# A change to a kernel

A Trainium2 kernel in raw Bass. Each change is traced through the code before it is run; then its result is given, and at the end why.

## The inputs

From the reference program:

~~~python
D_MODEL = 1024
BATCH = 1
SEQ = 256
DEPTH = 1
N_Q_HEADS = 16
N_KV_HEADS = 2
HEAD_DIM = 64
Q_PER_KV = N_Q_HEADS // N_KV_HEADS
WINDOW = 128
BLOCK = 128
ROPE_THETA = 500000.0
ROPE_DIM = HEAD_DIM // 4
ATTN_W = N_Q_HEADS * HEAD_DIM
KV_W = N_KV_HEADS * HEAD_DIM
CONV_CH = D_MODEL
CONV_WIDTH = 31
D_FF = 2816
PLE_DIM = 256
EPS = 1e-6
NEG_INF = -1e30
SPLIT_SIZES = (ATTN_W, KV_W, KV_W, 2 * CONV_CH, 2 * D_MODEL)
D_IN = sum(SPLIT_SIZES)
N_MOD = 9
GLA_HEADS = 4
GLA_DK = D_MODEL // 2
GLA_DV = D_MODEL
GLA_HK = GLA_DK // GLA_HEADS
GLA_HV = GLA_DV // GLA_HEADS
GLA_RANK = 16
GLA_TAU = 16.0
GLA_CHUNK = 64
FOX_HEADS = 16
FOX_HD = D_MODEL // FOX_HEADS
FOX_W = FOX_HEADS * FOX_HD
Q_BLOCK = 128
SPLITS = (GLA_DK, GLA_DK, GLA_DV, GLA_RANK, GLA_DV, FOX_W, FOX_W, FOX_W, FOX_HEADS, D_MODEL, D_MODEL)
IN_COLS = 2 * GLA_DK + 2 * GLA_DV + GLA_RANK + 3 * FOX_W + FOX_HEADS + 2 * D_MODEL
_drawn_inputs = setup_inputs
def setup_inputs(seed=0):
    out = dict(first_inputs(seed))
    for name, value in second_inputs(seed + 1).items():
        if name != "x":
            out[name + "_2"] = value
    return out
def setup_inputs(seed=0):
    import zlib
    import numpy as np
    out = dict(_drawn_inputs(seed))
    spreads = {}
    factors = {'mix_norm': 2.753,
     'q_norm': 8.0,
     'k_norm': 8.0,
     'sinks': 32.934,
     'dw_b': 4.133,
     'conv_ln_g': 3.019,
     'conv_ln_b': 8.0,
     'ffn2_norm': 3.12,
     'ple_gate_norm': 42.515,
     'g_post_2': 12.546,
     'b_a_2': 6.257,
     'b_f_2': 64.0,
     'g_gla_2': 29.6,
     'ple_norm': 6.191,
     'w_pb_2': 4.959}
    for name, (base, spread) in spreads.items():
        noise = np.random.default_rng([zlib.crc32(name.encode()), seed]).standard_normal(out[name].shape)
        drawn = base * np.exp(spread * noise) if base else spread * noise
        out[name] = __import__('jax').numpy.asarray(drawn.astype(out[name].dtype))
    for name, factor in factors.items():
        out[name] = (out[name] * factor).astype(out[name].dtype)
    return out
~~~

## The kernel

This version passes the check below. Parts that the changes do not touch are left out, as marked.

~~~python
from contextlib import ExitStack
import concourse.bass as bass
from concourse import mybir
F32 = mybir.dt.float32
F32R = mybir.dt.float32r
BF16 = mybir.dt.bfloat16
I32 = mybir.dt.int32
ALU = mybir.AluOpType
ACT = mybir.ActivationFunctionType
AX = mybir.AxisListType.X
P = 128
S = 256
T = S // P
D = 1024
# ... lines 15 to 20 left out
RING = 8
LEAD = 2
EPS = 1e-6
# ... lines 24 to 26 left out
HD = 64
GH = 4
GDK = 128
GDV = 256
# ... lines 31 to 62 left out
def two_blocks(nc, A, consts, out):
    ctx = ExitStack()
    with ctx:
# ... lines 66 to 75 left out
        def keep(name, shape, dt=F32):
            return place(name, shape, dt)[0]
        raw, RAW0, e = place("raw", [P, RING, UNIT])
        w_lo, _, _ = place("w_lo", [P, RING, UNIT], F32R, RAW0)
        w_hi = keep("w_hi", [P, RING, UNIT], F32R)
        x = keep("x", [P, T, D])
        a_hi = keep("a_hi", [P, KC, S], F32R)
        a_lo = keep("a_lo", [P, KC, S], F32R)
        b_hi, B0, _ = place("b_hi", [P, KC, S], F32R)
        b_lo = keep("b_lo", [P, KC, S], F32R)
        m_hi, _, _ = place("m_hi", [P, D], F32R, B0)
        m_lo, _, _ = place("m_lo", [P, D], F32R, B0 + 8192)
        GT, GT0, _ = place("GT", [P, 3, D])
        const = keep("const", [P, C_GLA])
        onesr = keep("onesr", [P, P], F32R)
        identb = keep("identb", [P, P], BF16)
        maskD = keep("maskD", [P, P], BF16)
        maskWD = keep("maskWD", [P, 2 * P], BF16)
        par = keep("par", [P, KC, NROW])
        csil = keep("csil", [P, KC])
        gain0 = keep("gain0", [P, KC])
        modA = keep("modA", [P, 3, KC])
        modB = keep("modB", [P, 3, KC])
        gq = keep("gq", [P, HD])
        gk = keep("gk", [P, HD])
        sinkb = keep("sinkb", [P, NH])
        bfb = keep("bfb", [P, NH])
        baT = keep("baT", [P, GH])
        wa2 = keep("wa2", [16, 512])
        ss = keep("ss", [P, 2])
        rstd = keep("rstd", [P, 2])
        pss = keep("pss", [P, 2])
        prs = keep("prs", [P, 2])
        rt = keep("rt", [P, 3, 36])
# ... lines 110 to 115 stand in the diff
        ARENA2 = at[0]
        ada = keep("ada", [P, 3, D])
        acc_m = keep("acc_m", [P, 2, D])
        brow = keep("brow", [1, D])
# ... lines 120 to 123 left out
        h, _, _ = place("h", [P, T, D], F32, HB)
# ... lines 125 to 127 left out
        prow, _, e = place("prow", [NROW, D], F32, ARENA)
# ... lines 129 to 133 left out
        qkv, Q0, e = place("qkv", [P, T, 1280], F32, e)
        gates, _, e = place("gates", [P, T, 2 * D], F32, e)
# ... lines 136 to 139 left out
        lnb, _, e = place("lnb", [P, 2, S], F32, e)
        lnt, _, _ = place("lnt", [P, 3, S], F32, B0)
        qsq, _, e = place("qsq", [P, T, 18, HD], F32, B0)
# ... lines 143 to 147 left out
        kdup, _, e = place("kdup", [P, T, 2, 2, HD], F32, e)
# ... lines 149 to 165 left out
        ga_ss, _, e = place("ga_ss", [P, 5, 8], F32, e)
# ... lines 167 to 171 left out
        ya, _, e = place("ya", [P, GH, S], F32, e)
        la, _, e = place("la", [P, GH, S], F32, e)
# ... lines 174 to 176 left out
        qd, _, e = place("qd", [P, GH * S], F32, e)
# ... lines 178 to 184 left out
        oat, _, e = place("oat", [P, T, D], F32, e)
        ps = ctx.enter_context(nc.psum_tensor("ps", [P, 8, 512], F32))
# ... lines 187 to 195 left out
        def sem(name):
            if name not in sems:
                sems[name] = ctx.enter_context(nc.semaphore(name))
            return sems[name]
        units = []
        MIX = [("conv", 0), ("conv", 1), ("qkv", 0), ("qkv", 1), ("qkv", 2), ("conv", 2), ("conv", 3)]
# ... lines 202 to 207 stand in the diff
            for i in range(0, KC, 2):
                if c1 is None:
# ... lines 210 to 213 left out
        def row_units(W):
            v = W.rearrange("(c p) n -> p c n", p=P)
            first = len(units)
            for i in range(W.shape[0] // P):
                units.append(([v[:, i:i + 1, :]], 1, D))
# ... lines 219 to 227 left out
        for kind, j in MIX:
            if kind == "conv":
                cols_units(w_in, CA + j * HALF, 512, CB + j * HALF)
            elif kind == "qkv":
# ... lines 232 to 252 left out
        count = [0] * RING
        need = []
        for u in range(NU):
            count[u % RING] += 16 * len(units[u][0])
            need.append(count[u % RING])
# ... lines 258 to 266 left out
        NORM = {"f0": 0, "mix": 1, "f1": 2, "gate": 3, "f2": 4, "mix2": 5, "f3": 6}
        TURN = {"f0": 0, "mix": 1, "att": 2, "merge": 3, "f1": 4, "gate": 5, "f2": 6, "mix2": 7, "oa": 8, "att2": 9, "merge2": 10, "f3": 11}
        ONE_ROW = ["dw_b", "conv_ln_g", "conv_ln_b", "mix_norm", "ffn2_norm", "ple_gate_norm", "c_2"]
        MADE = {"merge": 0, "f2": 1, "mix2": 2, "oa": 3, "merge2": 4, "f3": 5}
        FOLDED = ["f0", "mix", "f1", "gate"]
        SCALE_ROW = {"mix": ("mix_norm", 0), "f1": ("ffn2_norm", 0), "gate": ("ple_gate_norm", 0)}
        def gain(key, c):
            if key == "f0":
                return gain0[:, c:c + 1]
            r = ROW[SCALE_ROW[key]]
# ... lines 277 to 282 stand in the diff
        POOL_CH = [0, 4]
        VECT_CH = [2, 6]
# ... lines 285 to 306 left out
        def _(sp):
            def load_unit(u):
# ... lines 309 to 311 left out
                dst = raw[:, u % RING, 0:nk * n].rearrange("p (c n) -> p c n", c=nk)
                if len(src) == 1:
                    sp.dma_start(dst, src[0]).then_inc(landed[u % RING], 16)
                else:
                    sp.dma_start(dst[:, :, 0:n // 2], src[0]).then_inc(landed[u % RING], 16)
                    sp.dma_start(dst[:, :, n // 2:n], src[1]).then_inc(landed[u % RING], 16)
# ... lines 318 to 329 left out
        def _(pool):
            w_ada = A["w_ada_2"][0].rearrange("(c p) n -> c p n", p=P)
            def load_ada(i0, i1):
                for i in range(i0, i1):
# ... lines 334 to 336 left out
                    pool.dma_start(ada[:, i % 3, :], w_ada[k, :, m * D:(m + 1) * D]).then_inc(sem(f"ada_landed{i % 3}"), 16)
            def load_brow(g):
# ... lines 339 to 341 left out
                pool.dma_start(brow[:, :], A["b_ada_2"][0:1, m * D:(m + 1) * D]).then_inc(sem("brow_landed"), 16)
# ... lines 343 to 350 left out
            for dst, src in ((gq, "q_norm"), (gk, "k_norm"), (sinkb, "sinks"), (bfb, "b_f_2")):
                pool.dma_start(dst[:, :], A[src][0].partition_broadcast(P)).then_inc(sem("small_landed"), 16)
# ... lines 353 to 361 left out
            for g in range(2):
                c = POOL_CH[g]
                for k in range(1, TAPS):
# ... lines 365 to 368 left out
                    pool.tensor_tensor(y[:, c:c + 2, :], y[:, c:c + 2, :], prod[:, j % 2, :, :], ALU.add).then_inc(sem("pool_step"), 1)
# ... lines 370 to 380 left out
        def _(act):
            def hi_part(u):
                _, nk, n = units[u]
# ... lines 384 to 389 stand in the diff
                    if q == 0:
                        for i in range(XQ):
# ... lines 392 to 396 left out
                    act.activation(junk[:, t, :], x[:, t, :], ACT.Square, accum_out=ss[:, t:t + 1]).then_inc(sem("ss_ready"), 1)
            def turned_hi(key, hi=a_hi, units_between=False, cs=range(KC)):
                k = TURN[key]
                for c in cs:
# ... lines 401 to 405 left out
                    if key in FOLDED:
                        i = act.activation(hi[:, c, :], src, ACT.Copy, scale=gain(key, c))
                    elif key in MODS:
                        g = MODS[key]
                        i = act.activation(hi[:, c, :], src, ACT.Identity, scale=modA[:, g, c:c + 1], bias=modB[:, g, c:c + 1])
# ... lines 411 to 413 left out
            def post_squares(key, junk, end=None):
                for t in range(T):
                    if end is not None and t == 0:
                        act.wait_ge(sem("first_tile"), POST[key] + 1)
                    elif end is not None:
                        act.wait_ge(used, end)
                    act.activation(junk[:, t, :], wide(t), ACT.Square, accum_out=pss[:, t:t + 1]).then_inc(sem("pss_ready"), 1)
            def ffn_part(f):
                up, dn = ffn[f]
                for j in range(UPB):
                    w.to(up + 4 * j + 6)
                    if j == 0 and f < 2:
                        act.wait_ge(sem("rstd_ready"), NORM[FFN[f]] + 1)
                    if j == 0 and f == 0:
                        act.wait_ge(sem("par_ready"), 1)
                        act.activation(csil[:, :], par[:, :, ROW[("c_2", 0)]], ACT.Silu).then_inc(sem("csil_ready"), 1)
# ... lines 430 to 433 left out
                    for t in range(T):
                        if j >= 2:
                            act.wait_ge(sem("hid_ready"), f * UPB + j - 1)
                        act.activation(sg[:, j % 2, t, :], acc(t, j % 2)[:, 0:HALF], ACT.Silu,
# ... lines 438 to 443 stand in the diff
                    act.activation(m_hi[:, :], acc_m[:, (3 * f + 2) % 2, :], ACT.Copy).then_inc(sem("gate_hi"), 1)
                w.to(dn + FC + 3)
# ... lines 446 to 449 left out
            def weigh2(i):
# ... lines 451 to 458 left out
                for q in range(nh):
                    act.activation(pr2[:, i % 2, q * L:(q + 1) * L], ps[:, 4, q * L:(q + 1) * L], ACT.Exp, bias=s[:, 1, q:q + 1],
# ... lines 461 to 470 left out
            def products(n, limit=2 * TAP2):
                for i in range(made[0], min(made[0] + n, limit)):
# ... lines 473 to 480 left out
                    else:
# ... lines 482 to 484 left out
                        ins = act.activation(prod[:, j % 2, half, :], src, ACT.Copy, scale=par[:, c, k:k + 1])
                    ins.then_inc(sem("conv_product"), 1)
                made[0] = max(made[0], min(made[0] + n, limit))
            def weigh(i):
# ... lines 489 to 498 left out
                for q in range(nh):
                    act.activation(pr[:, i % 2, q * L:(q + 1) * L], ps[:, 4, q * L:(q + 1) * L], ACT.Exp, bias=s[:, 1, q:q + 1],
                                   scale=qs[:, n, h0 + q:h0 + q + 1], accum_out=s[:, 2, q:q + 1]).then_inc(sem("a1_exp"), 1)
                act.wait_ge(sem("a1_sink"), i + 1)
                act.activation(s[:, 3, 0:nh], s[:, 4, 0:nh], ACT.Exp).then_inc(sem("a1_exp"), 1)
# ... lines 504 to 514 left out
            turned_hi("f0", units_between=True)
            w.to(4)
            norm_squares("f0", h)
# ... lines 518 to 529 stand in the diff
                    act.activation(uT[:, 2 * j:2 * j + 2, TAPS - 1:], ps[:, 4 + j % 2, :].rearrange("p (c n) -> p c n", c=2),
                                   ACT.Copy).then_inc(sem("uT_ready"), 1)
                if A0 - 3 <= slot <= A0:
                    c = slot - A0 + 3
                    act.wait_ge(sem("q_turned"), c + 1)
                    act.activation(qT[:, 2 * c:2 * c + 2, :].rearrange("p c n -> p (c n)"), ps[:, Q_BANKS[c], :], ACT.Copy)\
                       .then_inc(sem("qT_ready"), 1)
                if 0 <= a < NG:
# ... lines 538 to 543 stand in the diff
                act.wait_ge(used, M1 + slot + 1)
                if p == 0:
                    act.wait_ge(sem("rstd_ready"), NORM["mix"] + 1)
                for t in range(T):
                    r = rstd[:, t:t + 1]
                    if kind == "conv":
                        if j >= 2:
                            act.wait_ge(sem("cub_ready"), j - 1)
                        act.activation(csg[:, j % 2, t, :], acc(t, p % 2)[:, HALF:], ACT.Sigmoid, scale=r).then_inc(sem("csg_ready"), 1)
                    elif kind == "qkv":
                        n = 512 if j < 2 else 256
                        act.activation(qkv[:, t, 512 * j:512 * j + n], acc(t, p % 2)[:, 0:n], ACT.Copy, scale=r).then_inc(sem("mix_evac"), 1)
                    else:
                        act.activation(gates[:, t, 512 * j:512 * j + 512], acc(t, p % 2), ACT.Copy, scale=r).then_inc(sem("mix_evac"), 1)
# ... lines 558 to 561 left out
                products(6)
            products(2 * TAP2)
            for half in range(2):
# ... lines 565 to 575 stand in the diff
                g, b = ROW[("conv_ln_g", 0)], ROW[("conv_ln_b", 0)]
                act.activation(cf[:, c, :], y[:, c, :], ACT.Silu, scale=par[:, c, g:g + 1], bias=par[:, c, b:b + 1]).then_inc(sem("cf_ready"), 1)
# ... lines 578 to 593 left out
            act.wait_ge(sem("rstd_ready"), NORM["gate"] + 1)
            w.to(u_pg + KC + 2)
            act.activation(st[:, 0, 0, 0:T], rstd[:, :], ACT.Sigmoid)
            w.to(u_pg + KC + 3)
            for t in range(T):
                if t == 0:
                    act.wait_ge(sem("first_tile"), 1)
# ... lines 601 to 613 stand in the diff
                    act.wait_ge(sem("alow_turned"), 1)
                    act.activation(alT[:, :], ps[0:16, 6, 0:S], ACT.Copy).then_inc(sem("alT_ready"), 1)
                    act.wait_ge(sem("nf_ready"), 1)
                    act.activation(lf[:, 1, :, :], lf[:, 1, :, :], ACT.Exp).then_inc(sem("act_step"), 1)
                    act.wait_ge(sem("act_step"), 1)
                    act.activation(lf[:, 1, :, :], lf[:, 1, :, :], ACT.Ln, bias=1.0).then_inc(sem("lnf_ready"), 1)
                if b in (2, 3):
                    act.wait_ge(sem("z_turned"), b - 1)
                    dst = (qa if b == 2 else ka)[:, :, :].rearrange("p h n -> p (h n)")
                    act.activation(dst, ps[:, 4:6, :].rearrange("p b n -> p (b n)"), ACT.Copy).then_inc(sem("qka_ready"), 1)
                if b == 3:
                    act.wait_ge(sem("na_ready"), 1)
                    act.activation(la[:, :, :], la[:, :, :], ACT.Exp).then_inc(sem("act_step"), 1)
                    act.wait_ge(sem("act_step"), 2)
                    act.activation(la[:, :, :], la[:, :, :], ACT.Ln, bias=1.0).then_inc(sem("lna_ready"), 1)
                if 8 <= b <= 11:
                    act.wait_ge(sem("z_turned"), b - 5)
                    dst = qb if b < 10 else kb
                    for i in range(2):
                        h0 = 8 * (b % 2) + 2 * i
                        act.activation(dst[:, h0:h0 + 2, :].rearrange("p h n -> p (h n)"), ps[0:AUG, 4 + i, :], ACT.Copy)\
                           .then_inc(sem("qkb_act"), 1)
            w.to(M2 + 4)
            for b in range(13):
                u1 = u_mix2[b + 1]
                if b >= 5:
                    w.to(u1 + 1)
                    act.wait_ge(sem("diff_ready"), b - 4)
                    act.activation(dd[:, :, :], dd[:, :, :], ACT.Exp, scale=1.0 / 16.0).then_inc(sem("decay_ready"), 1)
# ... lines 643 to 646 left out
                for t in range(T):
# ... lines 648 to 650 left out
                    elif b in (1, 2):
                        if b == 2:
                            act.wait_ge(sem("z_turned"), 1)
                        i = act.activation(zt[:, t, :], src, ACT.Copy, scale=GDK ** -0.5 if b == 1 else 1.0)
                    elif b in (3, 4):
                        i = act.activation(va[:, t, 512 * (b - 3):512 * (b - 2)], src, ACT.Copy)
                    elif b in (5, 6):
                        i = act.activation(ra[:, t, 512 * (b - 5):512 * (b - 4)], src, ACT.Silu)
                    elif b in (7, 8, 9, 10):
                        act.wait_ge(sem("z_turned"), b - 5)
                        i = act.activation(aug[:, t, :, 0:HD], src.rearrange("p (h d) -> p h d", d=HD), ACT.Copy,
                                           scale=HD ** -0.5 if b < 9 else 1.0)
# ... lines 663 to 673 stand in the diff
                for t in range(T):
                    act.activation(gates2[:, t, 512 * b:512 * b + 512], acc(t, b % 2), ACT.Copy).then_inc(sem("gates2_evac"), 1)
# ... lines 676 to 690 left out
            for half in range(2):
                for t in range(T):
# ... lines 693 to 707 stand in the diff
                _, nk, n = units[u]
                dve.wait_ge(hi_ready, u + 1)
# ... lines 710 to 713 left out
            def then(ins):
                steps[0] += 1
                ins.then_inc(sem("dve_step"), 1)
                dve.wait_ge(sem("dve_step"), steps[0])
            def rsqrt(dst, src, scale, tmp, signal=None, count=0):
                v, a = tmp[0], tmp[1]
                then(dve.tensor_scalar(v, src, scale, EPS, ALU.mult, ALU.add))
                then(dve.tensor_scalar(dst.bitcast(I32), v.bitcast(I32), -0.5, 1597463007.0, ALU.mult, ALU.add))
                for n in range(3):
                    then(dve.tensor_tensor(a, dst, dst, ALU.mult))
                    then(dve.scalar_tensor_tensor(a, a, -0.5, v, ALU.mult, ALU.mult))
                    i = dve.scalar_tensor_tensor(dst, a, 1.5, dst, ALU.add, ALU.mult)
                    if n == 2 and signal is not None:
                        i.then_inc(signal, 1)
# ... lines 728 to 733 stand in the diff
                row_scales(key)
                for n in range(2):
                    for t in range(T):
                        c = slice(512 * n, 512 * (n + 1))
                        dve.tensor_scalar(h[:, t, c], x[:, t, c], rstd[:, t:t + 1], None, ALU.mult).then_inc(sem("h_ready"), 1)
            def folded_norm(key):
                turned_lo(key)
                row_scales(key)
# ... lines 742 to 748 stand in the diff
                        c = slice(512 * n, 512 * (n + 1))
                        dve.scalar_tensor_tensor(x[:, t, c], acc(t, n), factor, x[:, t, c], ALU.mult, ALU.add).then_inc(sem("x_ready"), 1)
            def turned_lo(key, hi=a_hi, lo=a_lo, units_between=False, cs=range(KC)):
                k = TURN[key]
                for c in cs:
# ... lines 754 to 760 left out
                    elif key in MODS:
                        g = MODS[key]
                        then(dve.tensor_scalar(shifted(c), src, modA[:, g, c:c + 1], modB[:, g, c:c + 1], ALU.mult, ALU.add))
# ... lines 764 to 805 left out
            def hidden_lo(f, j):
                dve.wait_ge(sem("hid_hi_ready"), f * UPB + j + 1)
                dst, hf = (b[:, 2 * j:2 * j + 2, :].rearrange("p c n -> p (c n)") for b in (hid_lo, hid_hi))
                dve.tensor_tensor(dst, ps[:, 4 + j % 2, :], hf.bitcast(F32), ALU.subtract).then_inc(sem("hid_lo_ready"), 1)
            def ada_products(i0, n):
                for i in range(i0, i0 + n):
# ... lines 812 to 819 left out
                    else:
                        dve.wait_ge(sem("ada_used"), i)
                        ins = dve.scalar_tensor_tensor(acc_m[:, m % 2, :], ada[:, i % 3, :], csil[:, k:k + 1], acc_m[:, m % 2, :],
                                                       ALU.mult, ALU.add)
                    ins.then_inc(sem("ada_used"), 1)
                    if m % 3 == 2 and k == KC - 1:
# ... lines 826 to 828 left out
                        dve.tensor_tensor(acc_m[0:1, m % 2, :], acc_m[0:1, m % 2, :], brow[:, :], ALU.add).then_inc(sem("brow_used"), 1)
# ... lines 830 to 832 left out
            def take_mods(key, j):
                for m in MOD_AT.get((key, j), ()):
                    dve.wait_ge(sem("mod_summed"), m + 1)
                    g, kind = m // 3, m % 3
                    if kind == 0:
                        i = dve.tensor_tensor(modB[:, g, :], ps[:, 6, 0:KC], par[:, :, ROW[("b_ada_2", m)]], ALU.add)
                    elif kind == 1:
                        r = ROW[("g_pre_2", g)]
                        then(dve.tensor_tensor(modA[:, g, :], ps[:, 6, 0:KC], par[:, :, ROW[("b_ada_2", m)]], ALU.add))
                        i = dve.scalar_tensor_tensor(modA[:, g, :], modA[:, g, :], 1.0, par[:, :, r], ALU.add, ALU.mult)
# ... lines 843 to 848 left out
            def add_post(key):
                n = POST[key]
                g = GT[:, MODS[key], :]
# ... lines 852 to 858 stand in the diff
                dve.wait_ge(sem("post_made"), 2 * n)
                dve.tensor_tensor(x[:, 1, :], x[:, 1, :], h[:, 1, :], ALU.add).then_inc(sem("x_ready"), 2)
                dve.wait_ge(sem("x_ready"), x_count[key])
            x_count = {"f2": 20, "mix2": 24, "f3": 28}
            def heaviest2(i):
# ... lines 864 to 868 left out
                then(dve.tensor_reduce(s[:, 0, 0:nh], src, AX, ALU.max))
                dve.tensor_scalar(s[:, 1, 0:nh], s[:, 0, 0:nh], -1.0, None, ALU.mult).then_inc(sem("a2_bias"), 1)
            def take_values2(i):
# ... lines 872 to 874 left out
                then(dve.reciprocal(s[:, 5, 0:nh], s[:, 2, 0:nh]))
                dve.wait_ge(sem("a2_values"), i + 1)
                dst = oat[:, n, h0 * HD:(h0 + nh) * HD].rearrange("p (h d) -> p h d", d=HD)
                src = ps[:, 5, 0:nh * HD].rearrange("p (h d) -> p h d", d=HD)
                dve.tensor_tensor(dst, src, s[:, 5, 0:nh].unsqueeze(2).to_broadcast([P, nh, HD]), ALU.mult).then_inc(sem("a2_evict"), 1)
            def heaviest(i):
# ... lines 881 to 887 left out
                then(dve.tensor_reduce(s[:, 0, 0:nh], src, AX, ALU.max))
                then(dve.tensor_tensor(s[:, 0, 0:nh], s[:, 0, 0:nh], nqs[:, n, h0:h0 + nh], ALU.mult))
                dve.tensor_tensor(s[:, 1, 0:nh], s[:, 0, 0:nh], nsink[:, h0:h0 + nh], ALU.min).then_inc(sem("a1_bias"), 1)
                dve.wait_ge(sem("a1_bias"), i + 1)
                dve.tensor_tensor(s[:, 4, 0:nh], sinkb[:, h0:h0 + nh], s[:, 1, 0:nh], ALU.add).then_inc(sem("a1_sink"), 1)
            def take_values(i):
# ... lines 894 to 899 left out
                dst = qkv[:, n, h0 * HD:(h0 + nh) * HD].rearrange("p (h d) -> p h d", d=HD)
                src = ps[:, 5, 0:nh * HD].rearrange("p (h d) -> p h d", d=HD)
                dve.tensor_tensor(dst, src, s[:, 5, 0:nh].unsqueeze(2).to_broadcast([P, nh, HD]), ALU.mult).then_inc(sem("a1_evict"), 1)
            tapped = [0]
            def conv(n, limit=2 * TAP2):
                for i in range(tapped[0], min(tapped[0] + n, limit)):
# ... lines 906 to 913 left out
                    if k == 0:
                        r = ROW[("dw_b", 0)]
                        ins = dve.tensor_scalar(part, src, par[:, c, 0:1], par[:, c, r:r + 1], ALU.mult, ALU.add)
                    else:
                        dve.wait_ge(sem("conv_step"), i - 1)
                        ins = dve.scalar_tensor_tensor(y[:, c, :] if k == TAPS - 1 else part, src, par[:, c, k:k + 1], part, ALU.mult, ALU.add)
                    ins.then_inc(sem("conv_step"), 1)
                tapped[0] = max(tapped[0], min(tapped[0] + n, limit))
            def gate_product(buf, part, done, t):
                dve.tensor_tensor(buf[:, t, part * D:(part + 1) * D], wide(t), buf[:, t, part * D:(part + 1) * D], ALU.mult)\
                   .then_inc(sem(done), 1)
            def merge(buf, done):
                for n in range(2):
                    a, b = slice(512 * n, 512 * (n + 1)), slice(D + 512 * n, D + 512 * (n + 1))
                    for t in range(T):
                        dve.tensor_tensor(buf[:, t, b], behind(t)[:, a], buf[:, t, b], ALU.mult).then_inc(sem(done), 1)
                    for t in range(T):
                        dve.wait_ge(sem(done), 2 * n + t + 1)
                        dve.tensor_tensor(buf[:, t, a], buf[:, t, a], buf[:, t, b], ALU.add).then_inc(sem("h_ready"), 1)
            dve.wait_ge(sem("gain0_turned"), 1)
            dve.tensor_copy(gain0[:, :], ps[:, 1, 0:KC]).then_inc(sem("gain0_ready"), 1)
            dve.wait_ge(sem("gain0_ready"), 1)
# ... lines 936 to 941 stand in the diff
            dve.tensor_copy(maskD[:, :], const[:, C_D:C_D + P]).then_inc(sem("mask_ready"), 1)
            dve.tensor_copy(maskWD[:, 0:P], const[:, C_W:C_W + P]).then_inc(sem("mask_ready"), 1)
# ... lines 944 to 948 left out
            folded_norm("mix")
            dve.memset(uT[:, :, 0:TAPS - 1], 0.0).then_inc(sem("uT_ready"), 1)
# ... lines 951 to 964 stand in the diff
                    r = rs36[:, 18 * t:18 * t + NH]
                    dve.tensor_scalar(qs[:, t, :], r, HD ** -0.5, None, ALU.mult).then_inc(sem("qs_ready"), 1)
                    dve.tensor_scalar(nqs[:, t, :], r, -HD ** -0.5, None, ALU.mult).then_inc(sem("qs_ready"), 1)
                    kn = zt_[:, NH:, :]
                    then(dve.tensor_tensor(kn, kn, rs36[:, 18 * t + NH:18 * t + 18].unsqueeze(2).to_broadcast([P, 2, HD]), ALU.mult))
                    dve.tensor_tensor(zt_[:, 0:NH, :], zt_[:, 0:NH, :], gq[:, :].unsqueeze(1).to_broadcast([P, NH, HD]), ALU.mult)
                    then(dve.tensor_tensor(kn, kn, gk[:, :].unsqueeze(1).to_broadcast([P, 2, HD]), ALU.mult))
                elif part == 4:
# ... lines 973 to 978 left out
                    then(i)
                else:
                    for t in range(T):
                        dve.tensor_tensor(z[:, t, :, 0:8], rope[:, t, 0, :, :], rope[:, t, 1, :, :], ALU.subtract)
                        i = dve.tensor_tensor(z[:, t, :, 8:16], rope[:, t, 2, :, :], rope[:, t, 3, :, :], ALU.add)
                    then(i)
                    for t in range(T):
                        for g in range(2):
                            dve.tensor_copy(kdup[:, t, g, :, :], z[:, t, NH + g, :].unsqueeze(1).to_broadcast([P, 2, HD])).then_inc(sem("qk_ready"), 1)
                    dve.memset(kTz[:, :, :, :], 0.0).then_inc(sem("kTz_cleared"), 1)
            for slot in range(NMIX):
                p, i = slot // 4, slot % 4
                a = slot - A0
                if 0 <= a < NG:
                    heaviest(a)
                w.to(M1 + slot + 4)
                if 1 <= a <= NG:
                    take_values(a - 1)
                if Q1 <= slot < Q1 + 6:
                    shape_heads(slot - Q1)
                if i == 1:
                    take_mods("mix", p)
                if slot == A0 - 3:
                    dve.wait_ge(sem("k_turned"), 1)
                    dve.wait_ge(sem("kTz_cleared"), 1)
                    for g in range(2):
                        for half in range(2):
                            r = slice(half * HD, (half + 1) * HD)
                            dve.tensor_copy(kTz[r, g, half, :], ps[r, K_BANK, g * S:(g + 1) * S]).then_inc(sem("kT_ready"), 1)
                if slot > 10 and not Q1 <= slot < Q1 + 6:
                    conv(3 if slot < Q1 else 4, TAP2 if slot <= 30 else 2 * TAP2)
                if i == 3 and MIX[p][0] == "conv":
                    j = MIX[p][1]
                    for t in range(T):
# ... lines 1013 to 1015 left out
                        ins = dve.scalar_tensor_tensor(cub[:, j % 2, t, :], acc(t, p % 2)[:, 0:HALF], rstd[:, t:t + 1],
# ... lines 1017 to 1025 left out
            dve.wait_ge(sem("y_summed"), 1)
            then(dve.tensor_scalar(lnb[:, 0, :], ps[:, 6, 0:S], 1.0 / D, None, ALU.mult))
            for c in range(0, KC, 2):
                v = y[:, c:c + 2, :]
# ... lines 1030 to 1036 stand in the diff
            scaled(0)
            for c in range(0, KC, 2):
                if c + 2 < KC:
# ... lines 1040 to 1069 left out
            dve.wait_ge(sem("pss_ready"), 2)
            dve.wait_ge(sem("grow_landed"), 16)
            rsqrt(prs[:, :], pss[:, :], 1.0 / D, small(rt))
            for t in range(T):
                dve.scalar_tensor_tensor(emb[:, t, :], wide(t), prs[:, t:t + 1], grow[:, :], ALU.mult, ALU.mult).then_inc(sem("emb_ready"), 1)
            w.to(u_pg + KC + 3)
            dve.wait_ge(sem("emb_ready"), T)
            for t in range(T):
                dve.wait_ge(sem("gate_ready"), t + 1)
                then(dve.tensor_tensor(h[:, t, :], h[:, t, :], emb[:, t, :], ALU.mult))
                dve.tensor_tensor(x[:, t, :], x[:, t, :], h[:, t, :], ALU.add).then_inc(sem("x_ready"), 2)
# ... lines 1081 to 1090 left out
            def masked(i):
# ... lines 1092 to 1096 left out
                tmp = gtmp[:, :].rearrange("p (h n) -> p h n", n=P)
                for tile in range(T):
                    src = ps[:, 4 + tile, :].rearrange("p (h n) -> p h n", n=P)
                    if i == 0:
                        ins = dve.tensor_tensor(AT[:, tile, :, :], src, m, ALU.mult)
                    else:
                        then(dve.tensor_tensor(tmp, src, m, ALU.mult))
                        ins = dve.tensor_tensor(AT[:, tile, :, :], AT[:, tile, :, :], tmp, ALU.add)
# ... lines 1105 to 1126 left out
            for b in range(13):
# ... lines 1128 to 1136 left out
                if b == 2:
# ... lines 1138 to 1140 left out
                    for q in range(GH):
                        i = dve.tensor_scalar(ya[:, q, :], ps[:, 6 + q // 2, (q % 2) * S:(q % 2 + 1) * S], baT[:, q:q + 1], None, ALU.add)
                    then(i)
# ... lines 1144 to 1147 left out
                if b == 4:
                    dve.wait_ge(sem("lna_ready"), 1)
                    then(dve.scalar_tensor_tensor(la[:, :, :], ya[:, :, :], 0.0, la[:, :, :], ALU.min, ALU.subtract))
                    for q in range(GH):
                        dve.tensor_tensor_scan(bc[:, q, :], ones[:, 0:1].to_broadcast([P, S]), la[:, q, :], 0.0, ALU.mult, ALU.add)\
                           .then_inc(sem("bc_ready"), 1)
                    dve.wait_ge(sem("bc_ready"), GH)
# ... lines 1155 to 1157 left out
                    then(dve.memset(qd[:, :], 0.0))
                    then(dve.memset(kd[:, :], 0.0))
                if 8 <= b <= 11:
                    dve.wait_ge(sem("z_turned"), b - 5)
                    dst = qb if b < 10 else kb
                    for i in range(2, 4):
                        h0 = 8 * (b % 2) + 2 * i
                        dve.tensor_copy(dst[:, h0:h0 + 2, :].rearrange("p h n -> p (h n)"), ps[0:AUG, 4 + i, :]).then_inc(sem("qkb_dve"), 1)
# ... lines 1166 to 1168 left out
                if 7 <= b <= 10:
# ... lines 1170 to 1173 left out
                    one, col, sign = (HD, HD + 1, 1.0) if b < 9 else (HD + 1, HD, -1.0)
                    dve.memset(aug[:, :, :, one], 1.0).then_inc(sem("aug_ready"), 1)
# ... lines 1176 to 1182 stand in the diff
                    i = dve.scalar_tensor_tensor(va[:, t, c], ps[:, 4 + 2 * t + q // 2, (q % 2) * GDV:(q % 2 + 1) * GDV],
                                                 ga_ss[:, 1, t * GH + q:t * GH + q + 1], ggla[:, c], ALU.mult, ALU.mult)
# ... lines 1185 to 1212 left out
            add_post("mix2")
            w.to(u_wo2 + KC + 4)
            normalise("f3")
# ... lines 1216 to 1219 left out
        def _(pe):
            def slot(u, buf, kk, n, c0=0, c1=None):
# ... lines 1222 to 1249 left out
            def turn(key, src, pieces=range(4)):
                for b in pieces:
# ... lines 1252 to 1257 left out
                    if key in FOLDED and key != "f0" and b % 2 == 0:
                        pe.wait_ge(sem("x_ready"), 4 * (NORM[key] - 1) + b + 2)
# ... lines 1260 to 1428 left out
            def evacuated(p):
# ... lines 1430 to 1432 left out
                else:
                    pe.wait_ge(sem("mix_evac"), 2 * (j + 1) if kind == "qkv" else 6 + 2 * (j + 1))
# ... lines 1435 to 1487 left out
            i.then_inc(sem("y_summed"), 1)
# ... lines 1489 to 1492 left out
            i.then_inc(sem("y_summed"), 1)
# ... lines 1494 to 1591 left out
            for t in range(T):
                for q in range(GH):
                    dst = ps[:, 4 + 2 * t + q // 2, (q % 2) * GDV:(q % 2 + 1) * GDV]
# ... lines 1595 to 1659 left out
~~~

## The check

Each version is built for the chip and then run in the instruction-level simulator with its race detector on. The run must end, and the outputs must be finite and agree with the reference within bounds. A version can fail by a data race, a semaphore race, a deadlock, NaN or inf, wrong values, a read of memory that it has not written, or a refusal by the build. The simulator fills memory that was never written with NaN and refuses most reads of bytes that still belong to an earlier tile. The race detector takes semaphore waits and drains, with what follows from them, as order. Queue order serves between TensorE's matmuls and transposes, except in the row-tile case below; on another engine it does not order a compute instruction's write after an earlier compute instruction's read, whatever the distance. It also counts as data races, when nothing orders them, two engines on one PSUM bank and 32-partition quadrant, reads included; two matmuls from different row tiles of one tiling mode into one bank and quadrant; and two Pool instructions in which different Q7 cores both read or both write the same 16 partitions, the cores being counted from each operand's start partition. A wait on an engine's compute instruction covers its earlier compute instructions. Most reads of SBUF or PSUM bytes last written under another tensor's name are refused, padding included.

## Change 1, to the kernel above

~~~diff
--- before.py
+++ after.py
@@ -110,6 +110,7 @@
         rs36 = keep("rs36", [P, 36])
         st = keep("st", [P, 4, 6, 4])
         nsink = keep("nsink", [P, NH])
+        epsb = keep("epsb", [P, 2])
         kd, KD0, _ = place("kd", [P, GH * S])
         b_lo_f, _, _ = place("b_lo_f", [P, 2 * S], F32, KD0)
         prod, _, _ = place("prod", [P, 2, 2, S], F32, KD0)
@@ -202,6 +203,7 @@
         MIX += [("gate", i) for i in range(4)]
         MIX_AT = {b: p for p, b in enumerate(MIX)}
         NMIX = 4 * len(MIX)
+        Q1 = 4 * MIX_AT[("qkv", 2)] + 4
         def cols_units(W, c0, n, c1=None):
             v = W.rearrange("(c p) n -> p c n", p=P)
             first = len(units)
@@ -277,6 +279,7 @@
             return par[:, c, r:r + 1]
         MODS = {"f2": 0, "mix2": 1, "f3": 2}
         FFN = ["f0", "f1", "f2", "f3"]
+        ROOTS = ["heads", "ln", "f2", "f2_post", "mix2", "gla", "mix2_post", "f3", "f3_post"]
         XQ = 4
         XW = D // XQ
         POST = {"emb": 0, "f2": 1, "mix2": 2, "f3": 3}
@@ -384,6 +387,20 @@
                 act.wait_ge(landed[u % RING], need[u])
                 act.activation(w_hi[:, u % RING, 0:nk * n], raw[:, u % RING, 0:nk * n], ACT.Copy).then_inc(hi_ready, 1)
             w = Stream(hi_part)
+            tables = [0]
+            def load_table(f):
+                if tables[0] >= 1:
+                    act.wait_ge(sem("table_used"), tables[0])
+                tables[0] += 1
+                act.activation(epsb[:, 1:2], epsb[:, 0:1], f).then_inc(sem("table_used"), 1)
+            def square_root(key, dst, src, scale):
+                act.activation(dst, src, ACT.Sqrt, scale=scale, bias=epsb[:, 0:1]).then_inc(sem("sqrt_ready"), 1)
+            def norm_root(key):
+                act.wait_ge(sem("ss_ready"), 2 * NORM[key] + 2)
+                square_root(key, rt[:, 1, 0:2], ss[:, :], 1.0 / D)
+            def post_root(key):
+                act.wait_ge(sem("pss_ready"), 2 * POST[key] + 2)
+                square_root(key + "_post", rt[:, 1, 0:2], pss[:, :], 1.0 / D)
             def norm_squares(key, junk):
                 q = NORM[key]
                 for t in range(T):
@@ -438,6 +455,8 @@
                                        scale=rstd[:, t:t + 1] if f < 2 else 1.0).then_inc(sem("silu_ready"), 1)
                 w.to(dn + 5)
                 hidden_hi(f, UPB - 1)
+                if f >= 2:
+                    load_table(ACT.Sqrt)
                 w.to(dn + 7)
                 if f < 3:
                     act.wait_ge(sem("brow_used"), f + 1)
@@ -518,12 +537,15 @@
             ffn_part(0)
             w.to(ffn[0][1] + FC + 4)
             folded_norm("mix")
+            act.wait_ge(sem("eps_ready"), 1)
             for slot in range(NMIX):
                 p, i = slot // 4, slot % 4
                 a = slot - A0
                 if 1 <= a <= NG:
                     take_turned(a - 1)
                 w.to(M1 + slot + 4)
+                if slot == Q1:
+                    load_table(ACT.Sqrt)
                 if i == 2 and p >= 1 and MIX[p - 1][0] == "conv":
                     j = MIX[p - 1][1]
                     act.wait_ge(sem("conv_turned"), j + 1)
@@ -538,6 +560,10 @@
                     weigh(a)
                 if slot >= 7:
                     products(3, TAP2 if slot < 27 else 2 * TAP2)
+                if slot == Q1:
+                    act.wait_ge(sem("heads_summed"), 1)
+                    square_root("heads", rt[:, 1, :], rt[:, 2, :], 1.0 / HD)
+                    load_table(ACT.Sigmoid)
                 if i < 3:
                     continue
                 kind, j = MIX[p]
@@ -565,11 +591,15 @@
                 for t in range(T):
                     v = gates[:, t, D * half:D * half + D]
                     act.activation(v, v, ACT.Sigmoid).then_inc(sem("gates_ready"), 1)
+            load_table(ACT.Sqrt)
             w.to(u_ap + KC + 3)
             for c in range(0, KC, 2):
                 act.wait_ge(sem("yc_ready"), c // 2 + 1)
                 act.activation(ysq[:, c:c + 2, :], y[:, c:c + 2, :], ACT.Square).then_inc(sem("ysq_ready"), 1)
             w.to(u_cp + 2)
+            act.wait_ge(sem("y_summed"), 2)
+            square_root("ln", lnt[:, 1, :], ps[:, 5, 0:S], 1.0 / D)
+            load_table(ACT.Silu)
             for c in range(KC):
                 if c % 2 == 0:
                     act.wait_ge(sem("yn_ready"), c // 2 + 1)
@@ -601,13 +631,18 @@
                 else:
                     act.wait_ge(used, u_pg + KC)
                 act.activation(h[:, t, :], behind(t), ACT.Sigmoid, scale=rstd[:, t:t + 1]).then_inc(sem("gate_ready"), 1)
+            load_table(ACT.Sqrt)
             w.to(u_pg + KC + 4)
             norm_squares("f2", h)
+            norm_root("f2")
             turned_hi("f2")
+            load_table(ACT.Silu)
             ffn_part(2)
             post_squares("f2", h, ffn[2][1] + FC)
+            post_root("f2")
             w.to(ffn[2][1] + FC + 4)
             norm_squares("mix2", h)
+            norm_root("mix2")
             turned_hi("mix2")
             def between(b):
                 if b == 1:
@@ -663,11 +698,15 @@
                     else:
                         i = act.activation(vb[:, t, 512 * (b - 11):512 * (b - 10)], src, ACT.Copy)
                     i.then_inc(sem("mix2_evac"), 1)
+            load_table(ACT.Sqrt)
             for t in range(T):
                 act.wait_ge(sem("gla_out"), t + 1)
                 for q in range(GH):
                     act.activation((qd, kd)[t][:, q * GDV:(q + 1) * GDV], ps[:, 4 + 2 * t + q // 2, (q % 2) * GDV:(q % 2 + 1) * GDV],
                                    ACT.Square, accum_out=ga_ss[:, 0, t * GH + q:t * GH + q + 1]).then_inc(sem("gla_squares"), 1)
+            act.wait_ge(sem("gla_squares"), T * GH)
+            square_root("gla", ga_ss[:, 3, :], ga_ss[:, 0, :], 1.0 / GDV)
+            load_table(ACT.Exp)
             G = u_mix2[13]
             def evict_gates2(b):
                 act.wait_ge(used, G + 4 * b + 4)
@@ -693,15 +732,20 @@
                     v = gates2[:, t, D * half:D * half + D]
                     act.activation(v, v, ACT.Sigmoid).then_inc(sem("gates2_ready"), 1)
                     w.to(u_pa + 7 + 2 * half + t)
+            load_table(ACT.Sqrt)
             w.to(u_wo2 + 4)
             turned_hi("merge2")
             w.to(u_wo2 + KC + 3)
             post_squares("mix2", h, u_wo2 + KC)
+            post_root("mix2")
             w.to(u_wo2 + KC + 4)
             norm_squares("f3", h)
+            norm_root("f3")
             turned_hi("f3")
+            load_table(ACT.Silu)
             ffn_part(3)
             post_squares("f3", h, ffn[3][1] + FC)
+            post_root("f3")
         @block.vector
         def _(dve):
             def lo_part(u):
@@ -728,6 +772,19 @@
                         dve.wait_ge(signal, count)
                     else:
                         then(i)
+            def inverse_root(key, dst, src, scale, tmp, signal=None, count=0):
+                v, a = tmp[0], tmp[1]
+                then(dve.tensor_scalar(v, src, scale, EPS, ALU.mult, ALU.add))
+                dve.wait_ge(sem("sqrt_ready"), ROOTS.index(key) + 1)
+                then(dve.reciprocal(dst, a))
+                then(dve.tensor_tensor(a, dst, dst, ALU.mult))
+                then(dve.scalar_tensor_tensor(a, a, -0.5, v, ALU.mult, ALU.mult))
+                i = dve.scalar_tensor_tensor(dst, a, 1.5, dst, ALU.add, ALU.mult)
+                if signal is not None:
+                    i.then_inc(signal, 1)
+                    dve.wait_ge(signal, count)
+                else:
+                    then(i)
             def small(r, n=2):
                 return [rt[:, 0, 0:n], rt[:, 1, 0:n]]
             def normalise(key):
@@ -742,7 +799,10 @@
             def row_scales(key):
                 q = NORM[key]
                 dve.wait_ge(sem("ss_ready"), 2 * q + 2)
-                rsqrt(rstd[:, :], ss[:, :], 1.0 / D, small(rt), sem("rstd_ready"), q + 1)
+                if key in MODS:
+                    inverse_root(key, rstd[:, :], ss[:, :], 1.0 / D, small(rt), sem("rstd_ready"), q + 1)
+                else:
+                    rsqrt(rstd[:, :], ss[:, :], 1.0 / D, small(rt), sem("rstd_ready"), q + 1)
             def add_to_x(key, factor):
                 for n in range(2):
                     for t in range(T):
@@ -852,7 +912,7 @@
                 dve.wait_ge(sem("pss_ready"), 2 * n + 1)
                 dve.tensor_tensor(h[:, 0, :], wide(0), g, ALU.mult).then_inc(sem("post_made"), 1)
                 dve.wait_ge(sem("pss_ready"), 2 * n + 2)
-                rsqrt(prs[:, :], pss[:, :], 1.0 / D, small(rt))
+                inverse_root(key + "_post", prs[:, :], pss[:, :], 1.0 / D, small(rt))
                 dve.wait_ge(sem("post_made"), 2 * n - 1)
                 dve.scalar_tensor_tensor(x[:, 0, :], h[:, 0, :], prs[:, 0:1], x[:, 0, :], ALU.mult, ALU.add).then_inc(sem("x_ready"), 2)
                 dve.scalar_tensor_tensor(h[:, 1, :], wide(1), prs[:, 1:2], g, ALU.mult, ALU.mult).then_inc(sem("post_made"), 1)
@@ -936,6 +996,7 @@
             turned_lo("f0", units_between=True)
             w.to(4)
             row_scales("f0")
+            dve.memset(epsb[:, 0:1], EPS).then_inc(sem("eps_ready"), 1)
             dve.wait_ge(sem("const_landed"), 16)
             dve.tensor_copy(onesr[:, :], ones).then_inc(sem("onesr_ready"), 1)
             dve.tensor_copy(identb[:, :], ident).then_inc(sem("mask_ready"), 1)
@@ -951,14 +1012,15 @@
             dve.wait_ge(sem("small_landed"), 96)
             dve.tensor_scalar(nsink[:, :], sinkb[:, :], -1.0, None, ALU.mult).then_inc(sem("nsink_ready"), 1)
             z = qkv[:, :, 0:18 * HD].rearrange("p t (h d) -> p t h d", d=HD)
-            Q1 = 4 * MIX_AT[("qkv", 2)] + 4
             def shape_heads(part):
                 if part == 0:
                     dve.wait_ge(sem("mix_evac"), 6)
                     then(dve.tensor_tensor(qsq[:, :, :, :], z, z, ALU.mult))
-                    then(dve.tensor_reduce(rt[:, 2, :].rearrange("p (t h) -> p t h", t=T), qsq[:, :, :, :], AX, ALU.add))
+                    dve.tensor_reduce(rt[:, 2, :].rearrange("p (t h) -> p t h", t=T), qsq[:, :, :, :], AX, ALU.add)\
+                       .then_inc(sem("heads_summed"), 1)
+                    dve.wait_ge(sem("heads_summed"), 1)
                 elif part == 1:
-                    rsqrt(rs36[:, :], rt[:, 2, :], 1.0 / HD, small(rt, 36))
+                    inverse_root("heads", rs36[:, :], rt[:, 2, :], 1.0 / HD, small(rt, 36))
                 elif part in (2, 3):
                     t = part - 2
                     zt_ = z[:, t, :, :]
@@ -1030,7 +1092,7 @@
                 dve.tensor_tensor(v, v, lnb[:, 0, :].unsqueeze(1).to_broadcast([P, 2, S]), ALU.subtract).then_inc(sem("yc_ready"), 1)
             dve.wait_ge(sem("yc_ready"), KC // 2)
             dve.wait_ge(sem("y_summed"), 2)
-            rsqrt(lnb[:, 1, :], ps[:, 5, 0:S], 1.0 / D, [lnt[:, 0, :], lnt[:, 1, :]])
+            inverse_root("ln", lnb[:, 1, :], ps[:, 5, 0:S], 1.0 / D, [lnt[:, 0, :], lnt[:, 1, :]])
             def scaled(c):
                 v = y[:, c:c + 2, :]
                 dve.tensor_tensor(v, v, lnb[:, 1, :].unsqueeze(1).to_broadcast([P, 2, S]), ALU.mult).then_inc(sem("yn_ready"), 1)
@@ -1176,7 +1238,7 @@
                     dve.tensor_scalar(aug[:, :, :, col], f, sign, None, ALU.mult).then_inc(sem("aug_ready"), 1)
             masked(NSTEP - 1)
             dve.wait_ge(sem("gla_squares"), T * GH)
-            rsqrt(ga_ss[:, 1, :], ga_ss[:, 0, :], 1.0 / GDV, [ga_ss[:, 2, :], ga_ss[:, 3, :]])
+            inverse_root("gla", ga_ss[:, 1, :], ga_ss[:, 0, :], 1.0 / GDV, [ga_ss[:, 2, :], ga_ss[:, 3, :]])
             for t in range(T):
                 for q in range(GH):
                     c = slice(q * GDV, (q + 1) * GDV)
~~~

### Trace

1. Hunks in order.
- New SBUF tensor `epsb` [P, 2]; `Q1` moves to the shared scope; `ROOTS` lists nine keys.
- ScalarE helpers: `load_table` (reads `epsb[:, 0:1]`, writes `epsb[:, 1:2]`, semaphore `table_used`), `square_root` (`sqrt_ready`), `norm_root` and `post_root` (write `rt[:, 1, 0:2]`).
- `ffn_part`: a table load for f >= 2. ScalarE waits on `eps_ready` before the slot loop.
- Slot `Q1`: Sqrt load, root of `rt[:, 2, :]` into `rt[:, 1, :]` after `heads_summed`, Sigmoid load.
- "ln": ScalarE reads `ps[:, 5, 0:S]` and writes `lnt[:, 1, :]` after `y_summed` >= 2.
- Roots for f2, f2_post, mix2, gla (`ga_ss[:, 0]` into `ga_ss[:, 3]`), mix2_post, f3, f3_post, with table loads between.
- VectorE: `inverse_root` replaces `rsqrt` at those nine places; `epsb[:, 0:1]` is memset; the heads reduce now signals `heads_summed`.

2. `epsb`. VectorE runs `dve.memset(epsb[:, 0:1], EPS).then_inc(sem("eps_ready"), 1)` directly after `row_scales("f0")`. Is any ScalarE read earlier than `act.wait_ge(sem("eps_ready"), 1)`? `ffn_part(0)` has f = 0, so `if f >= 2` skips the load. The first read is at slot `Q1`: MIX_AT[("qkv", 2)] = 4, Q1 = 20, NMIX = 44. The wait comes first. `epsb[:, 1:2]` is only written, and load n+1 waits `table_used` >= n, which orders those writes. The values written are Sqrt, Sigmoid, Silu or Exp of 1e-6, all finite.

3. Is `eps_ready` reachable? The memset needs only VectorE's progress through `row_scales("f0")`, which ScalarE already needed at `act.wait_ge(sem("rstd_ready"), NORM[FFN[f]] + 1)` in `ffn_part(0)`. No cycle arises.

4. `sqrt_ready` counts. ScalarE issues heads (1), ln (2), f2 (3), f2_post (4), mix2 (5), gla (6), mix2_post (7), f3 (8), f3_post (9), matching `ROOTS.index(key) + 1`. Can ScalarE post increment n+1 before VectorE has waited for n? Each later root depends on data that VectorE makes after its `inverse_root` n: "ln" needs `yc_ready`, the norms need `x_ready`, the post roots need the block's matmuls. The waits before `norm_squares` lie in omitted lines.

5. Heads. VectorE slot 20 runs `shape_heads(0)`: waits `mix_evac` >= 6, reduces into `rt[:, 2, :]`, increments `heads_summed`. ScalarE made the sixth `mix_evac` at slot 19 (p = 4, i = 3), before its own slot 20. VectorE's `w.to(M1 + 24)` at slot 20 needs ScalarE's `w.to(M1 + slot + 4)` at slot 20, which precedes `act.wait_ge(sem("heads_summed"), 1)`. `products(3, ...)` stands before that wait and its inner waits are left out. The write of `rt[:, 1, :]` follows VectorE's earlier `rsqrt` uses, since `heads_summed` is a later VectorE instruction. Both engines read `rt[:, 2, :]` in SBUF, which is harmless. VectorE slot 21 reads `a` = `rt[:, 1, 0:36]` only after `sqrt_ready` >= 1. The removed `then` is replaced by `dve.wait_ge(sem("heads_summed"), 1)`.

6. Numerics. `a` = sqrt(scale·src + 1e-6), `dst` = 1/a, then one Newton step: `a = dst²`, `a = -0.5·a·v`, `dst = (a + 1.5)·dst`. The Trainium skill, "ScalarE: Activation LUTs", gives sqrt a loose budget of 65536 ULP, about 2^-7 relative. One Newton step squares that to about 1e-4 at worst, and the measured error is far smaller. Sources are sums of squares, so the argument is positive. The values hold.

7. "ln", the only root whose source is PSUM. ScalarE: `act.wait_ge(sem("y_summed"), 2)`, then `square_root("ln", lnt[:, 1, :], ps[:, 5, 0:S], 1.0 / D)`. VectorE: `dve.wait_ge(sem("y_summed"), 2)`, then the first line of `inverse_root`, `then(dve.tensor_scalar(v, src, scale, EPS, ALU.mult, ALU.add))` with src = `ps[:, 5, 0:S]`. Both read bank 5, columns 0 to 255, partitions 0 to 127, all four quadrants.

8. Does anything order these two reads? `dve.wait_ge(sem("sqrt_ready"), 2)` stands after the `tensor_scalar`, so it orders only the reciprocal. VectorE's earlier waits are `yc_ready` (its own) and `y_summed` (TensorE). The second `y_summed` follows ScalarE's `ysq_ready` squares, which precede the Sqrt, so it says nothing about the Sqrt. In the other direction, ScalarE's waits before the Sqrt are `table_used`, `yc_ready` up to 4, the `landed` waits inside `w.to(u_cp + 2)`, and `y_summed`. `yc_ready` = 4 is VectorE's last subtract, which precedes the `tensor_scalar`. The printed VectorE lines between `dve.wait_ge(sem("yc_ready"), KC // 2)` and `inverse_root` contain no `w.to`, so stream signals available then come from earlier instructions. A `w.to` wait on a later VectorE unit would sit behind `sqrt_ready` >= 2 and would be a cycle rather than an order. ScalarE's next wait on VectorE, `yn_ready`, comes after the Sqrt. Both reads are released by the same increment and are unordered.

9. The Trainium skill, "PSUM — Partial Sum Buffer", states that any two engines on one bank and quadrant collide, a ScalarE read against a VectorE read included. The check counts this pairing as a data race. Before the change only VectorE read bank 5 here. The finding stands on every schedule, because the ordering is absent whichever read runs first.

10. `lnt[:, 1, :]` lies at `B0`, shared with `qsq` and `b_hi`. ScalarE writes it under the name `lnt` before VectorE's reciprocal reads it. Its write follows `yc_ready`, which covers VectorE's earlier use of `qsq`. TensorE readers of that region, if any, are in omitted lines; `y_summed` >= 2 is the same TensorE wait that guarded VectorE's old write.

11. Norm and post roots. `norm_root("f2")` waits `ss_ready` >= 2·4 + 2 = 10, `post_root("f2")` waits `pss_ready` >= 4, and for f3 the figures are 14 and 8. These cover the accumulator writes on the same engine. The write to `rt[:, 1, 0:2]` must follow VectorE's last read of `a`: for f2 the embedding `rsqrt` precedes the `x_ready` increments; for mix2 and f3 `add_post` precedes them likewise. The `x_ready` wait of `norm_squares` is not printed. For post roots, ScalarE has waited on `hid_ready` or similar later VectorE work. All sources are SBUF.

12. "gla". `act.wait_ge(sem("gla_squares"), T * GH)` = 8 covers all writes of `ga_ss[:, 0, :]`. The root goes to `ga_ss[:, 3, :]`, which is `tmp[1]` on VectorE, read after `sqrt_ready` >= 6. That wait also keeps VectorE's reads of banks 4 to 7 behind ScalarE's squares.

13. Legality and space. Sqrt with an fp32 [128, 1] SBUF bias and an immediate scale is a normal ACTIVATE; one PSUM input on ScalarE or VectorE is legal. `epsb` holds 8 bytes per partition, though it shifts later placements slightly, and the total cannot be formed from the printed lines.

14. Weighing. The counts match and the printed lines show no cycle. The first fault met is the pair of reads of PSUM bank 5 at the convolution layer norm, certain on every schedule. Lesser possibilities are a stall around slot 20 through unprinted waits and a space refusal, neither shown by the code. The forecast is a failure by a data race, a PSUM bank conflict between ScalarE and VectorE.

Verdict before the run: it fails with a data race (chance of passing: 5 in 100).

### Result

The version failed with a data race.

~~~text
PsumBankConflict: PSUM bank conflict (core 0): Activation READ(ps) and the earlier DVE READ(ps) both use PSUM bank 5, partitions 0-31, and nothing orders them: the earlier instruction is DVE instruction #506 and engine Activation is only synchronized with DVE instructions through #505.
Prior Instruction I-4694 : DVE TensorScalarPtr wait:S[y_summed]>=2 out=[dt.float32@lnt_108_set:[[768, 128], [1, 256]]] in=[dt.float32@ps_set+2560:[[4096, 128], [1, 256]], 0.0009765625, 0.000001] op0=AluOpType.mult reverse0=False op1=AluOpType.add reverse1=False apply_transpose=False is_tensor_scalar_addr=False is_scalar_tensor_tensor=False is_tensor_tensor_scan=False negate_second_output=False  update:S[dve_step]++1
Current Instruction I-2384 : ACT Activation wait:S[y_summed]>=2 out=[dt.float32@lnt_108_set+256:[[768, 128], [1, 256]]] in=[dt.float32@ps_set+2560:[[4096, 128], [1, 256]], dt.float32@epsb_84_set:[[2, 128], [1, 1]], 0.0009765625, 0] func=ActivationFunctionType.Sqrt  update:S[sqrt_ready]++1
Prior Instruction Traceback:
  File
~~~

## Trying a fix

Steps 7 and 8 found it: DVE #506 is `inverse_root("ln")`'s `tensor_scalar`, and Activation, synchronized only through #505, reads bank 5 for Sqrt. The repair can order those reads; moving the existing `sqrt_ready` wait ahead does so. The other eight roots read SBUF.

~~~diff
--- before.py
+++ after.py
@@ -775,6 +775,6 @@
             def inverse_root(key, dst, src, scale, tmp, signal=None, count=0):
                 v, a = tmp[0], tmp[1]
+                dve.wait_ge(sem("sqrt_ready"), ROOTS.index(key) + 1)
                 then(dve.tensor_scalar(v, src, scale, EPS, ALU.mult, ALU.add))
-                dve.wait_ge(sem("sqrt_ready"), ROOTS.index(key) + 1)
                 then(dve.reciprocal(dst, a))
                 then(dve.tensor_tensor(a, dst, dst, ALU.mult))
~~~

At "ln" the count `sqrt_ready` >= 2 arrives only when ScalarE has finished reading bank 5, so the VectorE read follows it. No ScalarE root needs `v`, so the earlier wait adds no cycle, and counts and space stay the same. A hidden second fault remains possible: the reuse of `rt[:, 1, 0:2]` and of the `B0` bytes rests partly on left-out waits. The printed order favours a pass. Chance of passing: 85 in 100.

The patched version passed the check.

The pass confirms that this pair of reads is now ordered and that the earlier wait causes no deadlock; the patched version was not run on a chip. The patch cures the fault but adds more order than needed: the moved line holds for all nine roots, and the norm and post roots, with SBUF sources, give up the overlap of VectorE's `v` with ScalarE's Sqrt. Moving the wait for "ln" alone would keep that overlap.

## Why change 1 failed

The Trainium skill, "PSUM — Partial Sum Buffer", gives the deciding rule: two engines may not use one bank and quadrant at once, read against read included. By that page overlapping reads on a chip raise a collision error and mostly return wrong data (not run). In the original kernel `rsqrt` did the whole job on VectorE, so no ScalarE read competed.

The trace in hindsight. The forecast before the first run was right, and steps 7 to 9 decided it. Steps 4, 5, 10 and 11 rested partly on left-out lines, and step 11's "`hid_ready` or similar" was a guess. The patched version keeps the places of these steps, the `y_summed` wait of step 10 included, and moves only the `sqrt_ready` wait. Its pass therefore settles, for this check, the stall around slot 20, the writes to `lnt[:, 1, :]` and `rt[:, 1, 0:2]`, and the accuracy of one Newton step. The space doubt of step 13 closed when the build was accepted.

To carry over. When part of a computation moves to a second engine and it reads or writes PSUM, check that a wait orders the two engines' accesses to the same bank and 32-partition quadrant, reads included. Two waits on the same producer count order neither reader against the other.
